# A change to a kernel

A Trainium2 kernel in Tile. Each change is traced through the code before it is run; then its result is given, and at the end why.

## The inputs

From the reference program:

~~~python
D_MODEL = 1024
BATCH = 1
SEQ = 256
DEPTH = 2
DEC_BATCH = 1
DEC_SEQ = 1024
PAST_LEN = 128
N_META = 16
N_EVEN = (DEPTH + 1) // 2
N_ODD = DEPTH // 2
D_A = D_MODEL // 2
S5_GROUP = 16
G_A = D_A // S5_GROUP
S5_STATE = 64
D_B = D_MODEL // 2
H_B = 8
BW_B = D_B // H_B
LRU_C = 8.0
CONV_B = 4
CONV_B_LEFT = 2
D_IN_AB = D_A + 2 * D_B
D_MIX_AB = D_A + D_B
HEAD_DIM = 64
N_Q_HEADS = D_MODEL // HEAD_DIM
N_KV_HEADS = 4
GQ = N_Q_HEADS // N_KV_HEADS
D_QKV = (N_Q_HEADS + 2 * N_KV_HEADS) * HEAD_DIM
WINDOW = 128
BLOCK = 128
D_FF = 2816
CONV_F = 3
EPS = 1e-6
NEG = -1e30
kernel_name = 'hybrid_s5_rglru_swa_encoder'
~~~

The reference program's inputs, by name, type and shape:

~~~text
x_prompt: float32 [1, 256, 1024]
x_sample: float32 [1, 1024, 1024]
meta_tokens: float32 [16, 1024]
norm_mix_g: float32 [2, 1024]
norm_ffn_g: float32 [2, 1024]
final_norm_g: float32 [1024]
w_in_ab: float32 [1, 1024, 1536]
s5_lambda_re: float32 [1, 2, 32, 64]
s5_lambda_im: float32 [1, 2, 32, 64]
s5_log_dt: float32 [1, 2, 32]
s5_b_re: float32 [1, 2, 32, 64, 16]
s5_b_im: float32 [1, 2, 32, 64, 16]
s5_c_re: float32 [1, 2, 32, 16, 64]
s5_c_im: float32 [1, 2, 32, 16, 64]
s5_d: float32 [1, 512]
w_glu: float32 [1, 512, 512]
b_glu: float32 [1, 512]
lru_conv_w: float32 [1, 4, 512]
lru_conv_b: float32 [1, 512]
lru_w_r: float32 [1, 2, 8, 64, 64]
lru_b_r: float32 [1, 2, 512]
lru_w_i: float32 [1, 2, 8, 64, 64]
lru_b_i: float32 [1, 2, 512]
lru_lambda: float32 [1, 2, 512]
w_out_ab: float32 [1, 1024, 1024]
w_qkv: float32 [1, 1024, 1536]
w_o: float32 [1, 1024, 1024]
attn_sink: float32 [1, 16]
w_up: float32 [2, 1024, 5632]
ffn_conv_w: float32 [2, 3, 5632]
ffn_conv_b: float32 [2, 5632]
w_down: float32 [2, 2816, 1024]
~~~

## The kernel

This version passes the check below. Parts that the changes do not touch are left out, as marked.

~~~python
import math
from contextlib import ExitStack
import concourse.bass as bass
import concourse.tile as tile
from concourse import mybir
from concourse.masks import make_identity
F32 = mybir.dt.float32
FR = mybir.dt.float32r
AF = mybir.ActivationFunctionType
ALU = mybir.AluOpType
PSUM = bass.MemoryType.PSUM
DRAM = bass.MemoryType.DRAM
RIGHT = "right"
D = 1024
KD = 8
NM = 16
TA = 272
TB = 1040
COLA = 1
COLB = 274
W = 1316
CH = 438
NCH = 3
DFF = 2816
NF = DFF // 128
EPS = 1e-6
NH = 16
NKV = 4
STAY = (5, 6, 7)
def _tiles():
    out = []
    for col, n in ((COLA, TA), (COLB, TB)):
        base = len(out)
        for t in range(0, n, 128):
            out.append((col + t, min(128, n - t), col + max(0, t - 128), col + min(n, t + 256),
                        base + max(0, t // 128 - 1)))
    return out
TILES = _tiles()
SPLIT = sum(x[0] < COLB for x in TILES)
NT = TA + TB
PIECES = [(COLA, TA, 0), (COLB, 352, TA), (COLB + 352, 344, TA + 352), (COLB + 696, 344, TA + 696)]
NCHS = [(1 + CH * c, CH) for c in range(NCH)]
SEGS = {0: (3, COLA, COLA + TA, 0), 3: (8, COLB, COLB + 640, 3), 7: (12, COLB + 384, COLB + TB, 6)}
HCH = [(1, CH + 2), (CH + 3, CH), (2 * CH + 3, CH - 2)]
OCH = [(1, CH), (CH + 1, CH + 2), (2 * CH + 3, CH - 2)]
LAST = [max(t for t, x in enumerate(TILES) if x[0] < c0 + n) for c0, n in OCH]
BLOCKS = [divmod(x, 10) for x in (81, 82, 1, 11, 2, 12, 20, 30, 21, 31, 22, 32, 90, 40, 50, 91, 92, 41, 51, 60, 70, 61,
                                  71, 42, 52, 62, 72)]
AHEAD, WITH, THEN = 96, 15, 18
VISITS = [(0, 0, 12), (1, 0, 12), (2, 0, 7), (3, 0, 7, 5), (2, 7, 12), (3, 7, 12, 8)]
ORDER, LAG = "a0Pb1Pc2A3", 2
CCH = [(0, 440), (440, 436), (876, 436)]
NK = NT // 8
KA = TA // 8
RND = 1.5 * 2 ** 23
TURN = 6.283184
LRU_C = 8.0
class Trunk:
    def __init__(self, ctx, tc, ins, outs):
        self.ctx, self.tc, self.nc, self.i, self.o = ctx, tc, tc.nc, ins, outs
        pool = lambda n, b, **k: ctx.enter_context(tc.tile_pool(name=n, bufs=b, **k))
        self.const = pool("const", 1)
        self.dram = pool("dram", 1, space=DRAM)
        self.wraw = pool("wraw", 2)
        self.wsp = pool("wsp", 4)
        self.psum = pool("psum", 2, space=PSUM)
        self.turn = {}
        self.stages = [None, None, None]
    def dma(self, out, in_):
        self.nc.sync.dma_start(out=out, in_=in_)
    def bank(self, tags, shape=(128, 512)):
        k = self.turn[tags] = (self.turn.get(tags, -1) + 1) % len(tags)
        return self.psum.tile(list(shape), F32, tag=tags[k], name=f"ps_{tags[k]}")
    def store(self, out, in_, act=False):
        (self.nc.scalar if act else self.nc.gpsimd).dma_start(out=out, in_=in_)
    def setup(self):
        nc, const = self.nc, self.const
        self.ident = const.tile([128, 128], F32, tag="ident", name="ident")
        make_identity(nc, self.ident)
        self.ones = const.tile([128, 128], F32, tag="ones", name="ones")
        nc.vector.memset(self.ones, 1.0)
        self.mhalf = const.tile([128, 1], F32, tag="mhalf", name="mhalf")
        nc.vector.memset(self.mhalf, -0.5)
        self.eps = const.tile([128, 1], F32, tag="eps", name="eps")
        nc.vector.memset(self.eps, EPS)
        self.od = self.dram.tile([D, W], F32, tag="od", name="od")
        self.mu = const.tile([128, 32], F32, tag="mu", name="mu")
        self.rate = const.tile([128, 8], F32, tag="rate", name="rate")
        self.rs = self.dram.tile([NH, 128 * len(TILES)], F32, tag="rs", name="rs")
        self.hsp = self.dram.tile([128, KD, W], F32, tag="hsp", name="hsp")
    def small_vectors(self):
        flat = lambda a: a.rearrange("a b -> (a b)")
        i = self.i
        v = [i["norm_mix_g"][0], i["norm_ffn_g"][0], i["norm_mix_g"][1], i["norm_ffn_g"][1], i["b_glu"][0],
             flat(i["lru_conv_w"][0]), i["lru_conv_b"][0], flat(i["lru_b_r"][0]), flat(i["lru_b_i"][0]),
             flat(i["lru_lambda"][0])]
        self.vec = self.columns(v, "vec")
        self.gn = self.vec[:, 0:32].rearrange("p (l k) -> p l k", k=KD)
        self.bglu, self.cvw, self.cvb = self.vec[:, 32:36], self.vec[:, 36:52], self.vec[:, 52:56]
        self.lbr, self.lbi, self.llam = self.vec[:, 56:64], self.vec[:, 64:72], self.vec[:, 72:80]
        self.cw = [self.columns([flat(i["ffn_conv_w"][l]), i["ffn_conv_b"][l]], f"cw{l}") for l in range(2)]
    def columns(self, vecs, name):
        nc, tc = self.nc, self.tc
        rows = []
# ... lines 105 to 107 left out
        out = self.const.tile([128, len(rows)], F32, tag=name, name=name)
        with tc.tile_pool(name="cl", bufs=2) as p:
            for r0 in range(0, len(rows), 128):
                part = rows[r0:r0 + 128]
                t = p.tile([128, 128], F32, tag="r", name="r")
# ... lines 113 to 124 left out
    def split_tiles(self, pool):
        self.hh = pool.tile([128, KD, W], FR, tag="hh", name="hh")
        self.hl = pool.tile([128, KD, W], FR, tag="hl", name="hl")
    def h_tile(self, pool):
        self.h = pool.tile([128, KD, W], F32, tag="h", name="h")
    def token_jobs(self):
        for col, x, n in ((COLA, self.i["x_prompt"], TA), (COLB, self.i["x_sample"], TB)):
            yield col, self.i["meta_tokens"], 0, NM
            for t in range(0, n - NM, 128):
                yield col + NM + t, x[0], t, 128
    def load_tokens(self):
        nc, tc = self.nc, self.tc
        for c in (0, COLA + TA, COLB + TB, COLB + TB + 1):
            nc.vector.memset(self.h[:, :, c:c + 1], 0.0)
        with tc.tile_pool(name="ld", bufs=3) as p:
            for col, src, t, n in self.token_jobs():
                r = p.tile([128, D], F32, tag="r", name="r")
                self.dma(r[:n], src[t:t + n, :])
                for g in range(2):
                    ps = self.bank("ab", (128, 4, 128))
                    for k in range(4):
                        nc.tensor.transpose(ps[:, k, :n], r[:n, (4 * g + k) * 128:(4 * g + k + 1) * 128],
                                            self.ident[:n, :n])
                    nc.scalar.copy(self.h[:, 4 * g:4 * g + 4, col:col + n], ps[:, :, :n])
    def order(self, ins, before):
        self.tc.add_manual_dep(ins, before, mybir.DependencyInfo(
            mybir.DependencyClass.NoSync, mybir.DependencyReason.DATA), reason="order")
    def rstd(self, v, ss):
        n = ss.shape[0]
        self.nc.vector.tensor_scalar(out=v, in0=ss, scalar1=1.0 / D, scalar2=EPS, op0=ALU.mult, op1=ALU.add)
        self.nc.gpsimd.tensor_tensor(out=v, in0=v, in1=self.mhalf[:n].to_broadcast([n, v.shape[1]]), op=ALU.pow)
    def load_norm(self):
# ... lines 157 to 160 left out
        with tc.tile_pool(name="ln", bufs=2) as p:
            gb = p.tile([128, D], F32, tag="gb", name="gb", bufs=1)
            self.dma(gb, self.i["norm_mix_g"][0].rearrange("(o d) -> o d", o=1).to_broadcast([128, D]))
            for col, src, t, n in self.token_jobs():
                r = p.tile([128, D], F32, tag="r", name="r", bufs=3)
                y = p.tile([128, D], F32, tag="y", name="y")
                ss = p.tile([128, 2], F32, tag="ss", name="ss")
# ... lines 168 to 180 left out
    def unit(self, src, b=128, low=None):
        nc = self.nc
        raw = self.wraw.tile([128, 1024], F32, tag="raw", name="raw")
        hi = self.wsp.tile([128, 1024], FR, tag="whi", name="whi")
        lo = self.wsp.tile([128, 1024], FR, tag="wlo", name="wlo")
        self.dma(raw.rearrange("p (a b) -> p a b", b=b) if b < 1024 else raw, src)
        nc.scalar.copy(hi, raw)
        (low or nc.vector).tensor_tensor(out=lo, in0=raw, in1=hi.bitcast(F32), op=ALU.subtract)
        return hi, lo
    def mm3(self, ps, pairs, extra=()):
        for _ in self.mm3_steps(ps, pairs, extra):
            pass
    def mm3_steps(self, ps, pairs, extra=()):
        nc = self.nc
        n = len(pairs)
        for j, (ah, al, bh, bl) in enumerate(pairs):
            yield nc.tensor.matmul(ps, ah, bh, start=(j == 0), stop=False)
            yield nc.tensor.matmul(ps, ah, bl, start=False, stop=False)
            if j == n - 1:
                for o, a, b in extra:
                    yield nc.tensor.matmul(o, a, b, start=False, stop=False)
            yield nc.tensor.matmul(ps, al, bh, start=False, stop=(j == n - 1))
    def norm(self, which, chunks, spill=False):
        nc, p = self.nc, self.nrm
        tile = lambda tag, n, b=1: p.tile([128, CH + 2], F32, tag=tag, name=tag, bufs=b)[:, :n]
        st = {}
        parts = lambda n: [min(x, n - 110) for x in range(0, n, 110)]
        def square(c):
            c0, n = chunks[c]
            s = slice(c0, c0 + n)
            acc = st[c] = tile("acc", n)
            nc.scalar.activation(out=acc, in_=self.h[:, 0, s], func=AF.Square)
            for k in range(1, KD):
                sq = tile("t", n, 3)
                nc.scalar.activation(out=sq, in_=self.h[:, k, s], func=AF.Square)
                nc.vector.tensor_tensor(out=acc, in0=acc, in1=sq, op=ALU.add)
        def factors(c):
            ps = self.bank("c")
            for i, x in enumerate(parts(chunks[c][1])):
                nc.tensor.matmul(ps[:110, i:i + 1], st[c][:, x:x + 110], self.ones[:, 0:1])
            rs = st[c] = p.tile([128, 4], F32, tag="rs", name="rs", bufs=2)[:110]
            self.rstd(rs, ps[:110, 0:4])
        def spread(c):
            n = chunks[c][1]
            ps = self.bank("c")[:, :n]
            dg = tile("t", 440, 3)[:110].rearrange("p (i x) -> p i x", i=4)
            nc.vector.tensor_tensor(out=dg, in0=self.ident[:110, :110].rearrange("p (o x) -> p o x", o=1).to_broadcast([110, 4, 110]),
                                    in1=st[c].rearrange("p (i o) -> p i o", o=1).to_broadcast([110, 4, 110]), op=ALU.mult)
            for i, x in enumerate(parts(n)):
                nc.tensor.matmul(ps[:, x:x + 110], self.ones[:110], dg[:, i])
            st[c] = tile("y", n, 2)
            nc.scalar.copy(st[c], ps)
        def apply(c):
            c0, n = chunks[c]
            s = slice(c0, c0 + n)
            for k in range(KD):
                t = tile("t", n, 3)
                nc.vector.scalar_tensor_tensor(out=t, in0=self.h[:, k, s], scalar=self.gn[:, which, k:k + 1],
                                               in1=st[c], op0=ALU.mult, op1=ALU.mult)
                nc.scalar.copy(self.hh[:, k, s], t)
                nc.vector.tensor_tensor(out=self.hl[:, k, s], in0=t, in1=self.hh[:, k, s].bitcast(F32),
                                        op=ALU.subtract)
            if spill:
                nc.scalar.dma_start(out=self.hsp[:, :, s], in_=self.h[:, :, s])
            for x in (self.hh, self.hl):
                for q in {0: (0, COLA + TA), 1: (), 2: (COLB + TB, COLB + TB + 1)}[c]:
                    nc.vector.memset(x[:, :, q:q + 1].bitcast(F32), 0.0)
        return square, factors, spread, apply
    def ffn(self, l, norm, after):
        nc, tc = self.nc, self.tc
        wu, wd = self.i["w_up"][l], self.i["w_down"][l]
        cw = self.cw[l].rearrange("p (j m) -> p j m", j=4)
        def up_unit(m):
            return self.unit(wu[:, m * 128:(m + 1) * 128].rearrange("(k p) m -> p k m", p=128))
        with tc.tile_pool(name="act", bufs=6) as ap, tc.tile_pool(name="ft", bufs=2) as p:
            def conv(m, c, hi, lo, tag):
                ps = self.bank("ab")
                s = slice(CH * c, CH * c + CH + 2)
                self.mm3(ps[:, :CH + 2], [(hi[:, k * 128:(k + 1) * 128], lo[:, k * 128:(k + 1) * 128],
                                           self.hh[:, k, s], self.hl[:, k, s]) for k in range(KD)])
                t = p.tile([128, CH], F32, tag=tag, name=tag, bufs=4 if tag == "a" else 2)
                nc.scalar.activation(out=t, in_=ps[:, 1:CH + 1], func=AF.Identity,
                                     scale=cw[:, 1, m:m + 1], bias=cw[:, 3, m:m + 1])
                nc.vector.scalar_tensor_tensor(out=t, in0=ps[:, 0:CH], scalar=cw[:, 0, m:m + 1], in1=t,
                                               op0=ALU.mult, op1=ALU.add)
                nc.vector.scalar_tensor_tensor(out=t, in0=ps[:, 2:CH + 2], scalar=cw[:, 2, m:m + 1], in1=t,
                                               op0=ALU.mult, op1=ALU.add)
                return t
            def gate(f, c, a, ug):
                g = conv(NF + f, c, *ug, "g")
                nc.scalar.activation(out=g, in_=g, func=AF.Gelu_apprx_tanh)
                nc.vector.tensor_tensor(out=g, in0=g, in1=a, op=ALU.mult)
                xh = ap.tile([128, CH], FR, tag="xh", name="xh")
                xl = ap.tile([128, CH], FR, tag="xl", name="xl")
                nc.scalar.copy(xh, g)
                nc.vector.tensor_tensor(out=xl, in0=g, in1=xh.bitcast(F32), op=ALU.subtract)
                return xh, xl
            for f0 in range(0, NF, 2):
                fs = (f0, f0 + 1)
                acts, downs = {}, []
                if f0 == 0:
                    units = [up_unit(m) for m in (0, NF, 1, NF + 1)]
                    for c in range(NCH):
                        for f in fs:
                            if c == 0:
                                norm[2 * f](2)
                            a = conv(f, c, *units[2 * f], "a")
                            if c == 0:
                                norm[2 * f + 1](2)
                            acts[f, c] = gate(f, c, a, units[2 * f + 1])
                else:
                    for f in fs:
                        ua = up_unit(f)
                        a = [conv(f, c, *ua, "a") for c in range(NCH)]
                        ug = up_unit(NF + f)
                        for c in range(NCH):
                            acts[f, c] = gate(f, c, a[c], ug)
                downs = [self.unit(wd[f * 128:(f + 1) * 128, :], b=1024) for f in fs]
                for c in range(NCH):
                    for m in range(KD):
                        ps = self.bank("cd")
                        self.mm3(ps[:, :CH], [(downs[j][0][:, m * 128:(m + 1) * 128],
                                               downs[j][1][:, m * 128:(m + 1) * 128], *acts[f, c])
                                              for j, f in enumerate(fs)])
                        hs = self.h[:, m, 1 + CH * c:1 + CH * (c + 1)]
                        nc.vector.tensor_tensor(out=hs, in0=hs, in1=ps[:, :CH], op=ALU.add)
                        if f0 == NF - 2 and c and m in after:
                            after[m](c - 1)
    def exp_(self, p, x, n, tag, less_one=False):
        v = self.nc.vector
        T = lambda s: p.tile([128, n], F32, tag=f"{tag}{s}", name=f"{tag}{s}")
# ... lines 312 to 321 left out
        ki = p.tile([128, n], mybir.dt.int32, tag=f"{tag}i", name=f"{tag}i")
        v.tensor_copy(ki, k)
        two = ki.bitcast(F32)
# ... lines 325 to 331 left out
    def s5_params(self, keep, p):
        nc, v = self.nc, self.nc.vector
        i = self.i
        N = 32
        T = lambda s, n=N, dt=F32: p.tile([128, n], dt, tag=s, name=s)
        nat = p.tile([N, 2, 128], F32, tag="nat", name="nat")
# ... lines 338 to 343 left out
        ps = self.bank("c")
# ... lines 345 to 377 left out
        P = p.tile([128, 2, 9, N], F32, tag="P", name="P")
# ... lines 379 to 382 left out
        pt = p.tile([128, 4, N], F32, tag="pt", name="pt")
# ... lines 384 to 392 left out
        PX = keep.tile([128, 2, 10, N], F32, tag="PX", name="PX")
# ... lines 394 to 402 left out
        for _ in range(3):
# ... lines 404 to 407 left out
        PW = keep.tile([128, 2, 8, N], F32, tag="PW", name="PW")
        pw = p.tile([128, 8, N], F32, tag="pw", name="pw")
# ... lines 410 to 434 left out
        br, bi, tb = (p.tile([128, N, 16], F32, tag=n, name=n) for n in ("br", "bi", "tb"))
# ... lines 436 to 438 left out
        B = keep.tile([128, 2, N, 16], F32, tag="B", name="B")
# ... lines 440 to 455 left out
        th = keep.tile([128, 3, N], F32, tag="th", name="th")
# ... lines 457 to 460 left out
        dn = p.tile([N, 16], F32, tag="dnat", name="dnat")
        self.dma(dn, i["s5_d"][0].rearrange("(g c) -> g c", c=16))
        ps = self.bank("c")
        nc.tensor.transpose(ps[:16, :N], dn, self.ident[:N, :N])
        dsk = keep.tile([16, N], F32, tag="dsk", name="dsk")
        v.tensor_copy(dsk, ps[:16, :N])
        kt = keep.tile([128, NK], F32, tag="kt", name="kt")
        ki = p.tile([128, NK], mybir.dt.int32, tag="ki", name="ki")
        nc.gpsimd.iota(ki, pattern=[[1, NK]], base=0, channel_multiplier=0)
        v.tensor_copy(kt, ki)
        mk = keep.tile([128, NK], F32, tag="mk", name="mk")
# ... lines 472 to 474 left out
        hp = keep.tile([128, 1], F32, tag="hp", name="hp")
        v.memset(hp, math.pi / 2)
        st = keep.tile([128, 1], F32, tag="st", name="st")
        v.memset(st[0:64], TURN)
        v.memset(st[64:128], -TURN)
        rnd = keep.tile([128, 1], F32, tag="rnd", name="rnd")
        v.memset(rnd, RND)
        return PX, PW, B, th, dsk, kt, mk, hp, st, rnd
    def s5(self, p, params):
        nc, v, i = self.nc, self.nc.vector, self.i
        PX, PW, B, th, dsk, kt, mk, hp, st, rnd = params
        self.yd = self.dram.tile([128, 32, NK], F32, tag="yd", name="yd")
        halves = (slice(0, 64), slice(64, 128))
        big = lambda: p.tile([128, 4 * NK + 2], F32, tag="z", name="z", bufs=5)
        def tables(q):
            g4 = slice(4 * q, 4 * q + 4)
            cn = p.tile([64, 2, 128], F32, tag="cn", name="cn")
# ... lines 492 to 496 left out
            cc = p.tile([128, 2, 4, 16], F32, tag="cc", name="cc", bufs=2)
            nc.scalar.copy(cc.rearrange("p z g c -> p (z g c)"), ps[:, 0:128])
            x = p.tile([128, 2, 4, 10, 16], F32, tag="x", name="x", bufs=2)
            w = p.tile([128, 2, 4, 8, 16], F32, tag="w", name="w")
# ... lines 501 to 516 left out
            es = p.tile([128, 4, 2, 128], F32, tag="es", name="es", bufs=2)
# ... lines 518 to 523 left out
            wt = p.tile([16, 4, 240], F32, tag="wt", name="wt")
# ... lines 525 to 535 left out
            dI = p.tile([16, 4, 16], F32, tag="dI", name="dI")
# ... lines 537 to 539 left out
            T = p.tile([128, 4, 128], F32, tag="T", name="T", bufs=2)
# ... lines 541 to 543 left out
        def turns(b):
            m, f = (p.tile([128, 2, NK], F32, tag=t, name=t) for t in "mf")
# ... lines 546 to 554 left out
            cs = p.tile([128, 2, 2, NK], F32, tag="cs", name="cs", bufs=3)
# ... lines 556 to 558 left out
        def batch(b, x, es, T, u, cs):
            split = lambda t: t[:, 1:1 + 4 * NK].rearrange("p (g z k) -> p g z k", g=2, z=2)
            rot = lambda z, g: cs[:, z, g:g + 1].to_broadcast([128, 2, NK])
            mt = p.tile([128, 2, 2, NK], F32, tag="mt", name="mt")
# ... lines 563 to 598 left out
            ys = p.tile([128, 2, NK], F32, tag="ys", name="ys", bufs=2)
# ... lines 600 to 604 left out
        for q in range(8):
            mine, made = made, tables(q + 1) if q < 7 else None
            yield
            u = p.tile([128, 4, NK], F32, tag="u", name="u", bufs=2)
# ... lines 609 to 614 left out
    def project_in(self, p):
        nc, tc = self.nc, self.tc
        w = self.i["w_in_ab"][0]
        self.ud = self.dram.tile([512, 8, NK], F32, tag="ud", name="ud")
        self.xd = self.dram.tile([512, NT], F32, tag="xd", name="xd")
        self.gd = self.dram.tile([512, NT], F32, tag="gd", name="gd")
        wm = lambda m: self.unit(w[:, m * 128:(m + 1) * 128].rearrange("(k p) m -> p k m", p=128))
        for m in range(12):
# ... lines 623 to 628 left out
            st = p.tile([128, NT], F32, tag="st", name="st")
# ... lines 630 to 646 left out
            yield
    def store_cat(self, rows, t, t0, n):
        for a, b, col in ((0, TA, COLA), (TA, NT, COLB)):
            x, y = max(a, t0), min(b, t0 + n)
            if x < y:
                self.store(self.od[rows, col + x - a:col + y - a], t[:, x - t0:y - t0])
    def glu(self):
        nc, tc = self.nc, self.tc
        w = self.i["w_glu"][0]
        with tc.tile_pool(name="gl", bufs=2) as p:
            yg = p.tile([128, 4, NT], F32, tag="yg", name="yg", bufs=1)
            for blk in range(4):
                yt = p.tile([128, 8, NK], F32, tag="yt", name="yt")
                for g in range(8):
                    self.dma(yt[16 * g:16 * g + 16], self.yd[:, 8 * blk + g].rearrange("(j c) k -> c j k", c=16))
                nc.scalar.activation(out=yg[:, blk].rearrange("p (k j) -> p j k", j=8), in_=yt, func=AF.Gelu_apprx_tanh)
            us = [self.unit(w[256 * a:256 * a + 256].rearrange("(k p) m -> p k m", p=128), b=512) for a in range(2)]
            for t0, n in CCH:
                gh = p.tile([128, 4, 440], FR, tag="gh", name="gh")
                gl = p.tile([128, 4, 440], FR, tag="gl", name="gl")
                for k in range(4):
                    nc.scalar.copy(gh[:, k, :n], yg[:, k, t0:t0 + n])
                    nc.vector.tensor_tensor(out=gl[:, k, :n], in0=yg[:, k, t0:t0 + n], in1=gh[:, k, :n].bitcast(F32),
                                            op=ALU.subtract)
                for m in range(4):
                    ps = self.bank("a")
                    ws = lambda k, x: us[k // 2][x][:, (k % 2) * 512 + m * 128:(k % 2) * 512 + m * 128 + 128]
                    self.mm3(ps[:, :n], [(ws(k, 0), ws(k, 1), gh[:, k, :n], gl[:, k, :n]) for k in range(4)])
                    sg = p.tile([128, 440], F32, tag="sg", name="sg")
                    nc.scalar.activation(out=sg[:, :n], in_=ps[:, :n], func=AF.Sigmoid, bias=self.bglu[:, m:m + 1])
                    nc.vector.tensor_tensor(out=sg[:, :n], in0=sg[:, :n], in1=yg[:, m, t0:t0 + n], op=ALU.mult)
                    self.store_cat(slice(128 * m, 128 * m + 128), sg[:, :n], t0, n)
    def softplus_rate(self, p):
        v = self.nc.vector
        T = lambda s: p.tile([128, 8], F32, tag=s, name=s)
# ... lines 682 to 696 left out
        v.tensor_scalar(out=self.rate, in0=q, scalar1=-LRU_C, scalar2=None, op0=ALU.mult)
    def act_stage(self, stage, **k):
        ins = self.nc.scalar.activation(**k).ins
        if self.stages[0] != stage:
            self.stages = [stage, self.stages[2], None]
        if self.stages[1]:
            self.order(ins, self.stages[1])
        self.stages[2] = ins.name
    def rglru(self, p):
# ... lines 706 to 708 left out
        def front(blk):
            rows = slice(128 * blk, 128 * blk + 128)
            xt = p.tile([128, NT + 6], F32, tag="xt", name="xt")
# ... lines 712 to 715 left out
            wg = p.tile([128, 2, 2, 128], F32, tag="wg", name="wg", bufs=1)
# ... lines 717 to 721 left out
            xc = p.tile([128, NT], F32, tag="xc", name="xc")
# ... lines 723 to 729 left out
            for d in range(2):
                c = 4 * d + blk
                ri = [p.tile([128, NT], F32, tag="g", name="g", bufs=8) for x in range(2)]
# ... lines 733 to 740 left out
        def middle(blk, xc, gates):
            out = []
            for d in range(2):
                r, ig = gates[d]
                a = p.tile([128, NT], F32, tag="a", name="a")
# ... lines 746 to 748 left out
                for x in range(0, NT, NT // 2):
                    x = slice(x, x + NT // 2)
                    m = p.tile([128, NT // 2], F32, tag="m", name="m", bufs=1)
# ... lines 752 to 756 left out
        def back(blk, parts):
            rows = slice(128 * blk, 128 * blk + 128)
            gt = p.tile([128, NT + 6], F32, tag="xt", name="gt")[:, :NT]
# ... lines 760 to 791 left out
    def distance(self, pool):
        nc, tc = self.nc, self.tc
        d = self.nrm.tile([128, CH + 2], F32, tag="acc", name="dist")[:, :384]
        self.sink = pool.tile([128, NH], F32, tag="sink", name="sink")
        self.dma(self.sink, self.i["attn_sink"][0].rearrange("(o h) -> o h", o=1).to_broadcast([128, NH]))
        t = lambda: self.nrm.tile([128, CH + 2], F32, tag="t", name="t", bufs=3)[:, :384]
# ... lines 798 to 805 left out
    def project_v(self, p):
        nc = self.nc
        wq = self.i["w_qkv"][0]
        self.qs = self.dram.tile([2, NH, 64, W], F32, tag="qs", name="qs")
        self.ks = self.dram.tile([2, NKV, 64, W], F32, tag="ks", name="ks")
        self.vs = self.dram.tile([NKV, 128, len(TILES), 128], F32, tag="vs", name="vs")
        uv = [self.unit(wq[512 * j:512 * j + 512, 1280:1536].rearrange("(k p) m -> p k m", p=128), b=256)
              for j in range(2)]
        for t, (col, n, lo, hi, first) in enumerate(TILES):
# ... lines 815 to 822 left out
            st = p.tile([128, NKV, 128], FR, tag="vst", name="vst")
# ... lines 824 to 826 left out
            yield
    def columns_of(self, w, m, low=None):
        return self.unit(w[:, m * 128:(m + 1) * 128].rearrange("(k p) m -> p k m", p=128), low=low)
    def block(self, ps, unit, s):
        hi, lo = unit
        return self.mm3_steps(ps, [(hi[:, k * 128:(k + 1) * 128], lo[:, k * 128:(k + 1) * 128],
                                    self.hh[:, k, s], self.hl[:, k, s]) for k in range(KD)])
    def project_qk(self, m, c, unit):
        nc = self.nc
        c0, n = NCHS[c]
        ps = self.bank("a")
# ... lines 838 to 840 left out
        st = [self.nrm.tile([128, CH + 2], F32, tag="t", name="st", bufs=3)[:, :n].bitcast(FR) for _ in range(2)]
# ... lines 842 to 847 left out
    def attend(self, p, dist, g, t0, t9, *cuts):
# ... lines 849 to 851 left out
        for j in range(4):
            bias.append(p.tile([128, 384], F32, tag="bias", name="bias", bufs=5))
# ... lines 854 to 857 left out
        for t, (col, n, lo, hi, first) in list(enumerate(TILES))[t0:t9]:
            if t in cuts:
                ta, tb = t, cuts[cuts.index(t) + 1]
                dn = p.tile([128, 4 * nt], F32, tag="dn", name="dn", bufs=2)[:, :4 * (tb - ta)]
                nc.gpsimd.memset(dn, 1.0)
                dn = dn.rearrange("p (h t) -> p h t", h=4)
            if t in SEGS:
# ... lines 865 to 868 left out
                kk = p.tile([128, 2, (TA, 656, 656)[x]], FR, tag=f"kk{x}", name=f"kk{x}")
# ... lines 870 to 872 left out
                vv = p.tile([128, (3, 6, 6)[x], 128], FR, tag=f"vv{x}", name=f"vv{x}")
# ... lines 874 to 878 left out
            q = p.tile([128, 4, 128], FR, tag="q", name="q", bufs=3)
# ... lines 880 to 885 left out
            s = p.tile([128, 4, 385], F32, tag="s", name="s", bufs=3)
            mx = p.tile([128, 8], F32, tag="mx", name="mx", bufs=3)
            nc.gpsimd.tensor_copy(s[:n, :, nk:nk + 1], self.sink[:n, 4 * g:4 * g + 4].rearrange("p (h o) -> p h o", o=1))
            def score(j, n=n, nk=nk, lo=lo, hi=hi, off=off, k0=k0, q=q, kk=kk, s=s, mx=mx, t=t, ta=ta, tb=tb, dn=dn):
                h = 4 * g + j
                ps = self.bank("b")
# ... lines 892 to 903 left out
            def turned(x, t=t, ta=ta, tb=tb, dn=dn, n=n, kc=kc, s=s, parts=parts):
# ... lines 905 to 908 left out
                th = p.tile([128, 4, 128], FR, tag="th", name="th", bufs=3)
                tl = p.tile([128, 4, 128], FR, tag="tl", name="tl", bufs=3)
# ... lines 911 to 917 left out
            def values(x, t=t, col=col, n=n, kc=kc, vv=vv, first=first - v0, parts=parts):
# ... lines 919 to 928 left out
                ob = p.tile([64, 4, 128], F32, tag="ob", name="ob", bufs=2)
# ... lines 930 to 934 left out
    def factors(self, dn, g, ta, tb):
        nc = self.nc
        nt = tb - ta
        rn = self.pj.tile([128, NKV, 128], FR, tag="vst", name="rn")[:4 * nt, 0].bitcast(F32)
        ps = self.bank("b")[:4 * nt, :128]
        nc.vector.reciprocal(out=dn, in_=dn)
        nc.tensor.transpose(ps, dn.rearrange("p h t -> p (h t)"), self.ident)
        nc.scalar.copy(rn, ps)
        for j in range(4):
            self.dma(self.rs[4 * g + j, 128 * ta:128 * tb].rearrange("(t i) -> t i", i=128), rn[j * nt:(j + 1) * nt])
    def attention(self, pj, norm):
# ... lines 946 to 949 left out
        units, todo = {}, list(BLOCKS)
        def first(m):
            units[m] = self.columns_of(wq, m, nc.gpsimd)
            for _ in self.project_qk(m, 0, units[m]):
                pass
# ... lines 955 to 963 left out
        def prefetch():
            for m, _ in todo:
                if m not in units and len(units) < 4:
                    units[m] = self.columns_of(wq, m, nc.gpsimd)
            if all(m in units for m, _ in todo):
                for x in (f"o{m}" for m in outs):
                    if x not in units and len(units) < 4:
                        units[x] = self.columns_of(wo, int(x[1:]), nc.gpsimd)
        def filler():
# ... lines 973 to 979 left out
            while outs:
# ... lines 981 to 985 left out
                del units[f"o{m}"]
        def rows(count):
            while count and staged:
                k, c = staged[0]
                if any(x[1] <= c for x in todo) or min(self.closed[k // 2], self.valued[k // 2]) <= LAST[c]:
                    return
                self.stage(self.od, OCH[c], [k], True)
                staged.pop(0)
                count -= 1
        with tc.tile_pool(name="at", bufs=1) as p, tc.manual_schedule(engines={mybir.EngineType.PE}):
# ... lines 996 to 1035 left out
    def out_block(self, m, unit):
        nc = self.nc
        c0, n = OCH[0]
        s = slice(c0, c0 + n)
        r = self.nrm.tile([128, CH + 2], F32, tag="t", name="hr", bufs=3)[:, :n]
        self.dma(r, self.hsp[:, m, s])
        ps = self.bank("a")
        yield from self.block(ps[:, :n], unit, s)
        nc.vector.tensor_tensor(out=r, in0=r, in1=ps[:, :n], op=ALU.add)
        self.store(self.hsp[:, m, s], r)
    def stage(self, src, chunk, ks, scale, tile=None):
        nc = self.nc
        get = lambda tag, b: self.nrm.tile([128, CH + 2], F32, tag=tag, name=tag, bufs=b)
        c0, n = chunk
        s = slice(c0, c0 + n)
        for k in ks:
            r = tile() if tile else get("t", 3)
            for a, b in ((COLA, COLA + TA), (COLB, COLB + TB)):
                a, b = max(a, c0), min(b, c0 + n)
                if a < b:
                    self.dma(r[:, a - c0:b - c0], src[k * 128:(k + 1) * 128, a:b])
            if scale:
                f = get("y", 2)
                for a, b, at in ((COLA, COLA + TA, 0), (COLB, COLB + TB, 128 * SPLIT)):
                    a, b, at = max(a, c0), min(b, c0 + n), at - a
                    for x in range(2):
                        if a < b:
                            self.dma(f[64 * x:64 * x + 64, a - c0:b - c0],
                                     self.rs[2 * k + x:2 * k + x + 1, at + a:at + b].to_broadcast([64, b - a]))
                            if not x:
                                continue
                            nc.vector.tensor_tensor(out=r[:, a - c0:b - c0], in0=r[:, a - c0:b - c0],
                                                    in1=f[:, a - c0:b - c0], op=ALU.mult)
            for q in (COLA + TA, COLB + TB):
                if c0 <= q < c0 + n:
                    nc.gpsimd.memset(r[:, q - c0:q - c0 + 1], 0.0)
            nc.scalar.copy(self.hh[:, k, s], r[:, :n])
            nc.vector.tensor_tensor(out=self.hl[:, k, s], in0=r[:, :n], in1=self.hh[:, k, s].bitcast(F32),
                                    op=ALU.subtract)
    def project_out(self, src, w, residual, norm):
        nc, tc = self.nc, self.tc
        units = {}
        with tc.tile_pool(name="po", bufs=3) as p:
            if residual == "x":
                meta = p.tile([NM, D], F32, tag="meta", name="meta", bufs=1)
                self.dma(meta, self.i["meta_tokens"])
            for c, (c0, n) in enumerate(OCH if residual == "h" else HCH):
                s = slice(c0, c0 + n)
                if residual == "h":
                    nc.gpsimd.dma_start(out=self.h[:, :, s], in_=self.hsp[:, :, s])
                    if c == 0:
                        continue
                rows = []
                for col, x, nt in ((COLA, self.i["x_prompt"], TA), (COLB, self.i["x_sample"], TB)):
                    a, b = max(col, c0), min(col + NM, c0 + n)
                    if residual == "x" and a < b:
                        rows.append((a - c0, b - a, meta))
                    a, b = max(col + NM, c0), min(col + nt, c0 + n)
                    for t in range(a, b if residual == "x" else a, 128):
                        m = min(128, b - t)
                        xr = p.tile([128, D], F32, tag="xr", name="xr", bufs=5)
                        self.dma(xr[:m], x[0, t - col - NM:t - col - NM + m])
                        rows.append((t - c0, m, xr))
                if residual == "x" and c:
                    self.stage(src, (c0, n), [k for k in range(KD) if k not in STAY], False)
                for j, m in enumerate([*range(4, 8), *range(4)] if c == 1 else range(8)):
                    if c and j in (1, 4, 5, 6):
                        norm[max(0, j - 3)](c - 1)
                    if not (c and m in units):
                        if len(units) == 4:
                            units.pop(next(iter(units)))
                        units[m] = self.unit(w[:, m * 128:(m + 1) * 128].rearrange("(k p) m -> p k m", p=128))
                    hi, lo = units[m]
                    ps = self.bank("abcd")
                    extra = [(ps[:, a:a + t], xr[:t, m * 128:(m + 1) * 128], self.ident[:t, :t]) for a, t, xr in rows]
                    self.mm3(ps[:, :n], [(hi[:, k * 128:(k + 1) * 128], lo[:, k * 128:(k + 1) * 128],
                                          self.hh[:, k, s], self.hl[:, k, s]) for k in range(KD)], extra)
                    if residual == "x":
                        nc.scalar.copy(self.h[:, m, s], ps[:, :n])
                    else:
                        nc.vector.tensor_tensor(out=self.h[:, m, s], in0=self.h[:, m, s], in1=ps[:, :n], op=ALU.add)
    def final(self):
        nc = self.nc
        t4 = lambda tag: self.wsp.tile([128, D], FR, tag=tag, name=tag).bitcast(F32)
        jobs = [(COLA + NM + t, self.o["out_0"], t) for t in range(0, TA - NM, 128)]
        jobs += [(COLB + NM + t, self.o["out_1"], t) for t in range(0, TB - NM, 128)]
        fg = []
        def chunk(c):
            if not fg:
                fg.append(t4("wlo"))
                self.dma(fg[0], self.i["final_norm_g"].rearrange("(o d) -> o d", o=1).to_broadcast([128, D]))
            while jobs and jobs[0][0] + 128 <= 1 + CH * (c + 1):
                col, out, t = jobs.pop(0)
                y = t4("whi")
                ss = self.nrm.tile([128, 4], F32, tag="ss", name="ss", bufs=2)
                halves = []
                for g in range(2):
                    ps = self.bank("ab", (128, 4, 128))
                    for k in range(4):
                        nc.tensor.transpose(ps[:, k, :], self.h[:, 4 * g + k, col:col + 128], self.ident)
                    pv = ps.rearrange("p a b -> p (a b)")
                    nc.scalar.activation(out=y[:, g * 512:(g + 1) * 512], in_=pv, func=AF.Square, accum_out=ss[:, g:g + 1])
                    halves.append(pv)
                nc.vector.tensor_tensor(out=ss[:, 2:3], in0=ss[:, 0:1], in1=ss[:, 1:2], op=ALU.add)
                self.rstd(ss[:, 3:4], ss[:, 2:3])
                for g in range(2):
                    q = slice(g * 512, (g + 1) * 512)
                    nc.vector.scalar_tensor_tensor(out=y[:, q], in0=halves[g], scalar=ss[:, 3:4], in1=fg[0][:, q],
                                                   op0=ALU.mult, op1=ALU.mult)
                self.dma(out[0, t:t + 128, :], y)
        return chunk
    def mix(self, es):
        tc = self.tc
        pool = lambda n, b=1, **k: tc.tile_pool(name=n, bufs=b, **k)
        with ExitStack() as right, ExitStack() as left:
            pi = left.enter_context(pool("pi"))
            self.split_tiles(left.enter_context(pool("hn0")))
            a = self.project_in(pi)
            next(a)
            self.load_norm()
            with pool("keep", side=RIGHT) as keep:
                with pool("sa", side=RIGHT) as p:
                    params = self.s5_params(keep, p)
                self.small_vectors()
                with pool("sr") as p:
                    self.softplus_rate(p)
                with pool("s5", side=RIGHT) as p:
                    c = self.s5(p, params)
                    next(c)
                    for m in range(8):
                        next(a)
                        for _ in range(3):
                            next(c)
            b = self.rglru(right.enter_context(pool("rg", 2, side=RIGHT)))
            for m in range(4):
                next(a)
            next(b)
            left.close()
            self.glu()
            self.split_tiles(es.enter_context(pool("hn1")))
            for _ in b:
                pass
            self.stage(self.od, HCH[0], [k for k in range(KD) if k not in STAY], False,
                       lambda: self.wraw.tile([128, 1024], F32, tag="raw", name="r"))
    def run(self, ab=True, attn=True, ffn=True):
        tc = self.tc
        pool = lambda n, **k: tc.tile_pool(name=n, bufs=2 if n == "pj" else 1, **k)
        self.setup()
        with ExitStack() as es:
            if ab:
                self.mix(es)
            else:
                self.small_vectors()
                self.split_tiles(es.enter_context(pool("hn1")))
            self.nrm = es.enter_context(pool("nrm"))
            with pool("h1", side=RIGHT) as hp:
                self.h_tile(hp)
                norm, mixed, final = self.norm(1, HCH), self.norm(2, NCHS, True), self.final()
                if ab:
                    self.project_out(self.od, self.i["w_out_ab"][0], "x", norm)
                else:
                    self.load_tokens()
                    for c in range(2):
                        for f in norm:
                            f(c)
                after = {1: mixed[0], 4: mixed[1], 6: mixed[2]} if attn else {2: final}
                if ffn:
                    self.ffn(0, norm, after)
                else:
                    for c in range(2):
                        for f in after.values():
                            f(c)
                if not attn:
                    return final(2)
            with pool("pj") as pj:
                self.attention(pj, mixed)
            with pool("h2", side=RIGHT) as hp:
                self.h_tile(hp)
                norm, final = self.norm(3, OCH), self.final()
                self.project_out(self.od, self.i["w_o"][0], "h", norm)
                if ffn:
                    self.ffn(1, norm, {2: final})
                else:
                    final(0), final(1)
                final(2)
_OUTS = [((1, 256, 1024), "float32"), ((1, 1024, 1024), "float32")]
def build(tc, ins, outs):
    with ExitStack() as ctx:
        Trunk(ctx, tc, ins, outs).run()
def kernel(**inputs):
    import numpy as _np
    import concourse.bacc as _bacc
    import concourse.tile as _tile
    from concourse import mybir as _mybir
    from concourse.bass_utils import run_bass_kernel_spmd as _run
    nc = _bacc.Bacc("TRN2", target_bir_lowering=False, num_devices=1)
    arrays, ins, outs = {}, {}, {}
    for name, a in inputs.items():
        a = _np.ascontiguousarray(a)
        arrays[f"in_{name}"] = a
        ins[name] = nc.dram_tensor(f"in_{name}", a.shape, _mybir.dt.from_np(a.dtype), kind="ExternalInput").ap()
    for i, (shape, dtype) in enumerate(_OUTS):
        outs[f"out_{i}"] = nc.dram_tensor(f"out_{i}", shape, _mybir.dt.from_np(_np.dtype(dtype)),
                                          kind="ExternalOutput").ap()
    with _tile.TileContext(nc, schedule_with_timeline_sim=True) as tc:
        build(tc, ins, outs)
    r = _run(nc, [arrays], core_ids=[0])
    return tuple(r.results[0][f"out_{i}"] for i in range(len(_OUTS)))
~~~

## The check

Each version is built for the chip and then run in the instruction-level simulator with its race detector on. The run must end, and the outputs must be finite and agree with the reference within bounds. A version can fail by a data race, a semaphore race, a deadlock, NaN or inf, wrong values, a read of memory that it has not written, or a refusal by the build. The simulator fills memory that was never written with NaN and refuses most reads of bytes that still belong to an earlier tile. Tile gives a tile its slot at its first write; tiles of one tag take their slots in the order in which the code first writes them, while other ready work may be reordered; a deadlock over slots is found when the kernel is built.

## Change 1, to the kernel above

~~~diff
--- before.py
+++ after.py
@@ -47,6 +47,7 @@
 BLOCKS = [divmod(x, 10) for x in (81, 82, 1, 11, 2, 12, 20, 30, 21, 31, 22, 32, 90, 40, 50, 91, 92, 41, 51, 60, 70, 61,
                                   71, 42, 52, 62, 72)]
 AHEAD, WITH, THEN = 96, 15, 18
+PARTS = 3
 VISITS = [(0, 0, 12), (1, 0, 12), (2, 0, 7), (3, 0, 7, 5), (2, 7, 12), (3, 7, 12, 8)]
 ORDER, LAG = "a0Pb1Pc2A3", 2
 CCH = [(0, 440), (440, 436), (876, 436)]
@@ -1072,48 +1073,67 @@
             nc.scalar.copy(self.hh[:, k, s], r[:, :n])
             nc.vector.tensor_tensor(out=self.hl[:, k, s], in0=r[:, :n], in1=self.hh[:, k, s].bitcast(F32),
                                     op=ALU.subtract)
-    def project_out(self, src, w, residual, norm):
-        nc, tc = self.nc, self.tc
-        units = {}
-        with tc.tile_pool(name="po", bufs=3) as p:
-            if residual == "x":
-                meta = p.tile([NM, D], F32, tag="meta", name="meta", bufs=1)
-                self.dma(meta, self.i["meta_tokens"])
-            for c, (c0, n) in enumerate(OCH if residual == "h" else HCH):
-                s = slice(c0, c0 + n)
-                if residual == "h":
-                    nc.gpsimd.dma_start(out=self.h[:, :, s], in_=self.hsp[:, :, s])
-                    if c == 0:
-                        continue
+    def out_half(self, p, src, w):
+        nc = self.nc
+        raw = lambda: self.wraw.tile([128, 1024], F32, tag="raw", name="r")
+        units = [self.half_unit(w, 0, j) for j in range(4)]
+        for c0, n in HCH:
+            s = slice(c0, c0 + n)
+            self.stage(src, (c0, n), range(4), False, raw)
+            for j in range(4):
+                q = slice(256 * j, 256 * j + 256)
+                xr = raw().rearrange("p (a b) -> p a b", b=256)
                 rows = []
                 for col, x, nt in ((COLA, self.i["x_prompt"], TA), (COLB, self.i["x_sample"], TB)):
-                    a, b = max(col, c0), min(col + NM, c0 + n)
-                    if residual == "x" and a < b:
-                        rows.append((a - c0, b - a, meta))
                     a, b = max(col + NM, c0), min(col + nt, c0 + n)
-                    for t in range(a, b if residual == "x" else a, 128):
-                        m = min(128, b - t)
-                        xr = p.tile([128, D], F32, tag="xr", name="xr", bufs=5)
-                        self.dma(xr[:m], x[0, t - col - NM:t - col - NM + m])
-                        rows.append((t - c0, m, xr))
-                if residual == "x" and c:
-                    self.stage(src, (c0, n), [k for k in range(KD) if k not in STAY], False)
-                for j, m in enumerate([*range(4, 8), *range(4)] if c == 1 else range(8)):
-                    if c and j in (1, 4, 5, 6):
-                        norm[max(0, j - 3)](c - 1)
-                    if not (c and m in units):
-                        if len(units) == 4:
-                            units.pop(next(iter(units)))
-                        units[m] = self.unit(w[:, m * 128:(m + 1) * 128].rearrange("(k p) m -> p k m", p=128))
-                    hi, lo = units[m]
-                    ps = self.bank("abcd")
-                    extra = [(ps[:, a:a + t], xr[:t, m * 128:(m + 1) * 128], self.ident[:t, :t]) for a, t, xr in rows]
-                    self.mm3(ps[:, :n], [(hi[:, k * 128:(k + 1) * 128], lo[:, k * 128:(k + 1) * 128],
-                                          self.hh[:, k, s], self.hl[:, k, s]) for k in range(KD)], extra)
-                    if residual == "x":
-                        nc.scalar.copy(self.h[:, m, s], ps[:, :n])
-                    else:
-                        nc.vector.tensor_tensor(out=self.h[:, m, s], in0=self.h[:, m, s], in1=ps[:, :n], op=ALU.add)
+                    for a in range(a, b, 128):
+                        m = min(128, b - a)
+                        t = a - col - NM
+                        rows.append((a - c0, m, xr[:, len(rows)]))
+                        self.dma(rows[-1][2][:m], x[0, t:t + m, q])
+                if c0 == COLA:
+                    meta = p.tile([NM, 256], F32, tag="meta", name="meta", bufs=1)
+                    self.dma(meta, self.i["meta_tokens"][:, q])
+                    rows += [(COLA - c0, NM, meta), (COLB - c0, NM, meta)]
+                for m in range(2 * j, 2 * j + 2):
+                    ps = self.bank("a")
+                    e = slice(128 * (m % 2), 128 * (m % 2) + 128)
+                    extra = [(ps[:, a:a + t], x[:t, e], self.ident[:t, :t]) for a, t, x in rows]
+                    self.mm3(ps[:, :n], self.half_pairs(units[j], m, 0, s), extra)
+                    o = p.tile([128, CH + 2], F32, tag="o", name="o", bufs=1)[:, :n]
+                    nc.scalar.copy(o, ps[:, :n])
+                    self.store(self.hsp[:, m, s], o, True)
+                    yield
+    def half_unit(self, w, k, j):
+        return self.unit(w[128 * k:128 * k + 512, 256 * j:256 * j + 256].rearrange("(k p) m -> p k m", p=128), b=256)
+    def half_pairs(self, unit, m, k0, s):
+        at = lambda k: slice(256 * k + 128 * (m % 2), 256 * k + 128 * (m % 2) + 128)
+        return [(unit[0][:, at(k)], unit[1][:, at(k)], self.hh[:, k0 + k, s], self.hl[:, k0 + k, s]) for k in range(4)]
+    def project_out(self, src, w, half, norm):
+        nc = self.nc
+        units = {}
+        for c, (c0, n) in enumerate(HCH if half else OCH):
+            s = slice(c0, c0 + n)
+            nc.gpsimd.dma_start(out=self.h[:, :, s], in_=self.hsp[:, :, s])
+            if not (half or c):
+                continue
+            if half and c:
+                self.stage(src, (c0, n), [k for k in range(4, KD) if k not in STAY], False)
+            for j, m in enumerate([*range(4, 8), *range(4)] if c == 1 else range(8)):
+                if c and j in (1, 4, 5, 6):
+                    norm[max(0, j - 3)](c - 1)
+                u = m // 2 if half else m
+                if u not in units:
+                    if len(units) == 4:
+                        units.pop(next(iter(units)))
+                    units[u] = self.half_unit(w, 4, u) if half else self.columns_of(w, m)
+                ps = self.bank("abcd")
+                if half:
+                    self.mm3(ps[:, :n], self.half_pairs(units[u], m, 4, s))
+                else:
+                    for _ in self.block(ps[:, :n], units[u], s):
+                        pass
+                nc.vector.tensor_tensor(out=self.h[:, m, s], in0=self.h[:, m, s], in1=ps[:, :n], op=ALU.add)
     def final(self):
         nc = self.nc
         t4 = lambda tag: self.wsp.tile([128, D], FR, tag=tag, name=tag).bitcast(F32)
@@ -1173,9 +1193,14 @@
             left.close()
             self.glu()
             self.split_tiles(es.enter_context(pool("hn1")))
-            for _ in b:
-                pass
-            self.stage(self.od, HCH[0], [k for k in range(KD) if k not in STAY], False,
+            with pool("oh") as p:
+                part = self.out_half(p, self.od, self.i["w_out_ab"][0])
+                for _ in b:
+                    for _ in range(PARTS):
+                        next(part, None)
+                for _ in part:
+                    pass
+            self.stage(self.od, HCH[0], [k for k in range(4, KD) if k not in STAY], False,
                        lambda: self.wraw.tile([128, 1024], F32, tag="raw", name="r"))
     def run(self, ab=True, attn=True, ffn=True):
         tc = self.tc
@@ -1192,7 +1217,7 @@
                 self.h_tile(hp)
                 norm, mixed, final = self.norm(1, HCH), self.norm(2, NCHS, True), self.final()
                 if ab:
-                    self.project_out(self.od, self.i["w_out_ab"][0], "x", norm)
+                    self.project_out(self.od, self.i["w_out_ab"][0], True, norm)
                 else:
                     self.load_tokens()
                     for c in range(2):
@@ -1212,7 +1237,7 @@
             with pool("h2", side=RIGHT) as hp:
                 self.h_tile(hp)
                 norm, final = self.norm(3, OCH), self.final()
-                self.project_out(self.od, self.i["w_o"][0], "h", norm)
+                self.project_out(self.od, self.i["w_o"][0], False, norm)
                 if ffn:
                     self.ffn(1, norm, {2: final})
                 else:
~~~

### Trace

**Step 1. Hunks.**
- Hunk 1 adds `PARTS = 3`.
- Hunk 2 adds `out_half` (tags `raw`, `whi`, `wlo`, `meta`, `o`, PSUM tag `a`; reads `od`, writes `hh`/`hl[:, 0:4]` and `hsp`), `half_unit` and `half_pairs`. `project_out` drops pool `po`, always loads `h` from `hsp` and adds into it.
- Hunk 3 opens pool `oh`, interleaves `out_half` with the rest of `b`, and limits the trailing `stage` to k = 4.
- Hunks 4 and 5 pass `True` and `False` in place of `"x"` and `"h"`.

**Step 2. Weight slices.** `half_unit(w, 0, j)` takes rows 0:512 and columns 256j:256j+256 as [128, 4, 256]. `unit(b=256)` views `raw` as [128, 4, 256], so the shapes agree. Row block k sits at columns 256k:256k+256. For m = 0, `at(0)` = 0:128. For m = 5, j = 2, `at(1)` = 384:512, which is weight columns 640:768 = 128·5. For m = 7, `at(3)` = 896:1024. With k = 4 the rows are 512:1024, paired with `hh[:, 4 + k]`. The two halves cover all eight contraction blocks once.

**Step 3. Does `len(rows)` pass index 3 of `xr`?** HCH = (1, 440), (441, 438), (879, 436).
- Chunk 0: prompt a = 17, b = 273 gives 17 and 145, 128 rows each. Sample a = 290, b = 441 gives 290 (128) and 418 (23). Indices 0 to 3.
- Chunk 1: the prompt range (441, 273) is empty. The sample gives 128, 128, 128, 54.
- Chunk 2: b = min(1314, 1315) = 1314 gives 128, 128, 128, 51. The last t = 1263 − 290 = 973, and 973 + 51 = 1024, the end of `x_sample`.

The meta entries are appended after the indexing, at offsets 0 and 273, that is columns 1 and 274. Each extra matmul reads `x[:t, e]`, only the rows that its DMA wrote. Four entries fit exactly in every chunk.

**Step 4. PSUM group.** The first `mm3` matmul has `start=True` over `ps[:, :n]` on 128 partitions. The extras have `start=False` into sub-ranges of it, the furthest being offset 384 + 54 = 438 = n in chunk 1. The Trainium skill, "PSUM — Partial Sum Buffer", states that a matmul without `first_mm` adds where the bit is set, and the first matmul has set all n columns. It warns against two open groups in one bank. Each group here has its own `self.bank("a")` tile and closes before the `yield`. n ≤ 440 fits a bank, and no tag is new, so PSUM stays at 4 × 2 banks. ScalarE reads PSUM into `o` and the DMA reads SBUF, both legal.

**Step 5. `stage` inside `out_half`.** `self.nrm` does not exist yet. `get` is a lambda, bypassed when `tile` is given and `scale` is False, so it is never evaluated. `src[k*128:(k+1)*128]` for k = 0..3 is written by `glu` through `store_cat(slice(128*m, ...))`, with CCH covering 0..1312 = NT, and `glu()` precedes `out_half`. In chunk 0, r columns 0:272 and 273:440 come by DMA and column 272 from the memset at q = 273. In chunk 2, columns 0:435 come by DMA and column 435 from q = 1314. Every column of `r[:, :n]` has a writer. `hh` and `hl` are the `hn1` tiles, allocated on the line before the pool opens.

**Step 6. Slots: can a cycle form?**
- `whi`/`wlo` have 4 slots each. The four units take them once `glu`'s two are released, and hold them until chunk 2.
- `raw` has 2 slots, written in the order: 4 unit loads, r0..r3, xr0..xr3, then again per chunk. A unit's raw frees after its copy and subtract, an r likewise. xr_j frees after the matmuls of m = 2j+1, which also need `hh`, `hl`, `self.ident`, unit j, `meta` and bank `a`, all earlier in code.
- `meta` (1 slot) for j+1 follows the matmuls of j. `o` (1 slot) for m+1 follows the store of m.
- In `project_out`, u = m//2 takes the values 0..3, so `len(units) == 4` never coincides with a missing u. These loads wait for the `out_half` units, whose last readers are earlier in code. The `ffn` units follow in the same way.

The bodies of `front`, `middle` and `back` are partly left out. Their printed tiles all come from pool `rg`, and no printed line of theirs takes `raw` or `whi` across a `yield`. Every printed wait points backwards.

**Step 7. `hsp` and `h`.** `out_half` stores `hsp[:, m, s]` for 8 × 3 = 24 pairs. `for _ in part` drains what `PARTS` leaves, and `next(part, None)` tolerates exhaustion. `project_out` then reads `hsp[:, :, s]` over the same HCH slices, columns 1:1315, all written. The store is on the ACT queue and the load on GpSimd. The Trainium skill, "DMA: Bandwidth & Descriptors", states that only the completion semaphore orders two DMAs. `hsp` is a tile of pool `dram`, so Tile draws that wait from the access history, and also the one for the later spill in `apply`. The readers of `h` (`norm` on HCH and NCHS, `ffn` on 1:1315) stay inside 1:1315.

**Step 8. `hh` in the second half.** k = 4 is staged for chunk 0 in `mix` and for chunks 1 and 2 in `project_out`. k = 5..7 are excluded by `STAY` before and after the change, and their writer is in left-out lines. `norm[3](c-1)` overwrites `hh[:, :, chunk c-1]`, whose readers are all earlier in code, while chunk c reads disjoint columns. The removed pool `po` held only `meta` and `xr`, and no manual order goes with it.

**Step 9. Path `half=False`.** `continue` fires at c = 0 after the `hsp` load. For c ≥ 1, `not (c and m in units)` equals `u not in units`. `columns_of` and `block` build the same unit and pairs, and the old `extra` was empty. Nothing differs here.

**Step 10. SBUF bytes per partition while `oh` is open.**
- `const` 2976 (512 + 512 + 32 + 32 + 128 + 32 + 320 + 1408), `wraw` 8192, `wsp` 32768, `hn1` 84224.
- `rg`: xt 10560, wg 2048, xc 10496, g 41984, a 10496, m 2624, total 78208.
- `oh`: 1024 + 1760 = 2784.

The sum is 209152. The Trainium skill, "SBUF — State Buffer", gives about 208 KiB usable, which leaves about 3,700 bytes on the printed tiles. `oh` closes before `nrm` and `h1` open.

**Step 11. Weighing.** No fault was found on the printed lines. The values are the same sum, split into two fp32 parts. The riskiest new access is `xr[:, len(rows)]`, closed by the chunk bounds in `a, b = max(col + NM, c0), min(col + nt, c0 + n)`, which give exactly four entries. The residual risks, in order, are the space margin of about 3,700 bytes at build and a slot conflict with left-out `rglru` lines. The forecast is a pass.

Verdict before the run: it passes the check (chance of passing: 82 in 100).

### Result

The version passed the check.

## Why change 1 passed

A near version failed with a data race:

~~~text
PsumBankConflict: PSUM bank conflict (core 0): PE WRITE(ps_a_4015) and the earlier PE WRITE(ps_a_4015) both use PSUM bank 6, partitions 0-31, and nothing orders them: the earlier instruction is PE instruction #1821 and engine PE is only synchronized with PE instructions through #1792. PSUM collision: two Tensor Engine matmuls from different row tiles (stationary operands at SBUF partitions 0 and 32, tiling mode 32x128) write the same PSUM bank quadrant (partitions 0-127 and 0-127) without ordering. The PE array runs different row tiles of one tiling mode concurrently; on trn2 this is NRT error 1004 (PSUM_COLLISION) at 4 or more fp32 columns per matmul and silently wrong sums at 1-2 columns.
[cut]
~~~

From that version to this one:

~~~diff
--- before.py
+++ after.py
@@ -1087,15 +1087,17 @@
                 for col, x, nt in ((COLA, self.i["x_prompt"], TA), (COLB, self.i["x_sample"], TB)):
                     a, b = max(col + NM, c0), min(col + nt, c0 + n)
-                    rows += [(t, min(128, b - t), len(rows) + (t - a) // 128, 0, x[0], t - col - NM)
-                             for t in range(a, b, 128)]
-                rows += [(col, NM, 3, 32, self.i["meta_tokens"], 0) for col in (COLA, COLB) if c0 <= col < c0 + n]
-                for i, (col, m, a, p0, x, t) in enumerate(rows):
-                    if i < 5:
-                        self.dma(xr[p0:p0 + m, a], x[t:t + m, q])
+                    for a in range(a, b, 128):
+                        m = min(128, b - a)
+                        t = a - col - NM
+                        rows.append((a - c0, m, xr[:, len(rows)]))
+                        self.dma(rows[-1][2][:m], x[0, t:t + m, q])
+                if c0 == COLA:
+                    meta = p.tile([NM, 256], F32, tag="meta", name="meta", bufs=1)
+                    self.dma(meta, self.i["meta_tokens"][:, q])
+                    rows += [(COLA - c0, NM, meta), (COLB - c0, NM, meta)]
                 for m in range(2 * j, 2 * j + 2):
                     ps = self.bank("a")
                     e = slice(128 * (m % 2), 128 * (m % 2) + 128)
-                    extra = [(ps[:, col - c0:col - c0 + t], xr[p0:p0 + t, a, e], self.ident[p0:p0 + t, p0:p0 + t])
-                             for col, t, a, p0, _, _ in rows]
+                    extra = [(ps[:, a:a + t], x[:t, e], self.ident[:t, :t]) for a, t, x in rows]
                     self.mm3(ps[:, :n], self.half_pairs(units[j], m, 0, s), extra)
                     o = p.tile([128, CH + 2], F32, tag="o", name="o", bufs=1)[:, :n]
~~~

The weakest place is `extra` in `out_half`, where several small matmuls add residual rows into one `ps` tile. Disjoint columns do not make them safe. Different row tiles of one tiling mode must not write one bank quadrant at once, and software must order them; the message reports this collision.

The near version put the meta rows at `xr[p0:p0 + m, a]` with p0 = 32, beside the 23-row sample piece at partition 0 in the same index 3. The message names stationary operands at partitions 0 and 32 in tiling mode 32x128, both writing `ps_a_4015` in bank 6, with #1821 past the synchronized #1792. The 23-row piece is the only operand of at most 32 rows at partition 0 in that group, so the pair is that piece and a 16-row meta matmul after it.

The passing version loads `meta = p.tile([NM, 256], ...)` and takes `x[:t, e]` and `self.ident[:t, :t]`. Every stationary operand then starts at partition 0, one row tile. The row position follows the operands' start partition, so no two of these matmuls are different row tiles of one tiling mode, which is the pairing that the message reports. On a chip neither version was run; the PSUM page gives error 1004 for this pairing at 4 or more fp32 columns, and these matmuls write 16 and 23.

The trace in hindsight. One detail is false: Step 4 calls offset 384 + 54 = 438 in chunk 1 the furthest extra, but the 23-row piece of chunk 0 ends at 417 + 23 = 440, which is n there and still inside `ps[:, :n]`. The other steps hold. Steps 3 to 7 together carried the forecast, but none tested the real risk. Step 4 checked the written-bits and open groups for the extras and never asked at which partition their stationary operands start. Step 11 ranked `xr[:, len(rows)]` riskiest, not the row-tile collision that `x[:t, e]` closes. Steps 6 and 8 rested on left-out `rglru` lines, and Step 10 summed printed tiles only. The result settles those doubts for the build and the simulator: the space fits, no slot cycle forms, and k = 5..7 have a writer.

To carry over. When small matmuls of few rows are added into one PSUM tile, check the start partition of each stationary operand: operands at partitions 0 and 32 are different row tiles, and in one tiling mode their writes to one bank quadrant collide even on disjoint columns unless something orders them.
